# A change to a kernel

A Trainium2 kernel in raw Bass. Each change is traced through the code before it is run; then its result is given, and at the end why.

## The inputs

From the reference program:

~~~python
D_MODEL = 2048
BATCH = 1
SEQ = 256
DEPTH = 1
GRID_W = 64
N_META = 16
EPS = 1e-6
NEG_INF = -1e30
NA_HEADS = 8
NA_HEAD_DIM = 128
NA_WIN_ROWS = 8
NA_WIN_COLS = 16
NA_COL_BLOCK = 16
NA_KEY_COLS = NA_COL_BLOCK + NA_WIN_COLS
MLA_HEADS = 8
MLA_Q_RANK = 512
MLA_KV_RANK = 256
MLA_NOPE_DIM = 128
MLA_ROPE_DIM = 64
MLA_V_DIM = 128
MLA_QK_DIM = MLA_NOPE_DIM + MLA_ROPE_DIM
ROPE_THETA = 10000.0
Q_BLOCK = 128
D_FF = 5632
CONV_W = 3
NA_WIDTH = NA_HEADS * NA_HEAD_DIM
MLA_WIDTH = MLA_HEADS * MLA_V_DIM
D_MIX = NA_WIDTH + MLA_WIDTH
IN_COLS = 3 * NA_WIDTH + MLA_Q_RANK + MLA_KV_RANK + MLA_ROPE_DIM
IN_SPLITS = [NA_WIDTH, 2 * NA_WIDTH, 3 * NA_WIDTH, 3 * NA_WIDTH + MLA_Q_RANK, 3 * NA_WIDTH + MLA_Q_RANK + MLA_KV_RANK]
CONV_WIDTH = 3
CONV_GROUPS = 8
D_CONV = D_MODEL // 2
HGRN_HEADS = 8
HGRN_DK = 128
HGRN_DV = (D_MODEL // 2) // HGRN_HEADS
D_HGRN_K = HGRN_HEADS * HGRN_DK
D_HGRN_V = HGRN_HEADS * HGRN_DV
CHUNK = 64
N_MOD = 6
D_IN = sum(SPLITS)
def setup_inputs(seed=0):
    out = dict(first_inputs(seed))
    for name, value in second_inputs(seed + 1).items():
        if name != "x":
            out[name + "_2"] = value
    return out
def setup_inputs(seed=0):
    import zlib
    import numpy as np
    out = dict(_drawn_inputs(seed))
    spreads = {}
    factors = {'conv_b': 8.0,
     'b_ada_2': 3.462,
     'norm_mix_g_2': 8.0,
     'lb_param_2': 39.951,
     'gnorm_g_2': 200.0,
     'norm_ffn_g_2': 64.0,
     'norm_final_g_2': 21.337}
    for name, (base, spread) in spreads.items():
        noise = np.random.default_rng([zlib.crc32(name.encode()), seed]).standard_normal(out[name].shape)
        drawn = base * np.exp(spread * noise) if base else spread * noise
        out[name] = __import__('jax').numpy.asarray(drawn.astype(out[name].dtype))
    for name, factor in factors.items():
        out[name] = (out[name] * factor).astype(out[name].dtype)
    return out
~~~

## The kernel

This version passes the check below. Parts that the changes do not touch are left out, as marked.

~~~python
from contextlib import ExitStack
import numpy as np
import concourse.bass as bass
from concourse import mybir
F32 = mybir.dt.float32
F32R = mybir.dt.float32r
ALU = mybir.AluOpType
ACT = mybir.ActivationFunctionType
AX = mybir.AxisListType
P = 128
D = 2048
KD = D // P
# ... lines 13 to 83 left out
NGC = 3
# ... lines 85 to 93 left out
def make_plan():
# ... lines 95 to 97 left out
    def add(key, w, k0, nk, c0, ncols, operand, t0, t1, tiles=PAIR, banks=None):
# ... lines 99 to 116 left out
    add(("ckv", 0), "w_in", 0, 16, 3584, 256, X0, 0, T)
# ... lines 118 to 130 left out
    def ffn(b, wg, wu, wd, gate_x, up_x):
        for f in range(2):
            for g in range(HALF // 2):
                add((b, "gate", f, g), wg, 0, 16, 128 * (HALF * f + 2 * g), 256, *gate_x, PAIR, [0, 1])
                add((b, "up", f, g), wu, 0, 16, 128 * (HALF * f + 2 * g), 256, *up_x, PAIR, [2, 3])
# ... lines 136 to 201 left out
    for _ in range(n):
        yield
def emit(gen):
    for _ in gen:
        pass
MLA_ACT = ["a1", "a2", "a3", "sk", "sq", "vt", "ex0", "pt0", "ex1", "pt1", "ex2", "pt2", "out"]
MLA_DVE = ["n2", "rk", "rq", "n3", "n4", "ra", "rc", "rt", "mr0", "mx0", "rc0", "nm0", "mr1", "mx1", "rc1", "nm1", "mr2", "mx2", "rc2", "nm2"]
MLA_PE = ["rs", "rope", "vt", "s0", "pt0", "s1", "pt1", "s2", "pt2", "pv"]
NA_ACT = ["a1", "a3", "sk", "sq", "vt", "ex0", "pt0", "ex1", "pt1", "ex2", "pt2", "out"]
NA_DVE = ["rk", "rq", "n3", "mr0", "mx0", "rc0", "nm0", "mr1", "mx1", "rc1", "nm1", "mr2", "mx2", "rc2", "nm2"]
NA_PE = ["rs", "vt", "s0", "pt0", "s1", "pt1", "s2", "pt2", "pv"]
def event(names, name, n):
    return n * len(names) + names.index(name) + 1
NORM_CHUNKS = [16, 4, 2, 8, 8, 16, 16, 16]
NORM_SHIFT = [False, False, False, False, False, False, True, True]
NORM_SCALED = [16, 4, 2, 0, 0, 16, 16, 16]
NORM_X = [sum(NORM_SCALED[:n]) for n in range(9)]
NORM_HALF = [sum(NORM_SCALED[:n]) // 2 for n in range(9)]
NORM_Y = [sum(c // 2 for c, s in zip(NORM_CHUNKS[:n], NORM_SHIFT) if s) for n in range(9)]
N_IN, N_CQ, N_CKV, N_B, N_A, N_FFN1, N_MIX2, N_FFN2 = range(8)
PAIR_BASE = {N_CQ: 0, N_CKV: 2}
RAW_NORMS = [N_IN, N_FFN1, N_MIX2, N_FFN2]
RAW_KEY = {N_IN: ("cq", 0), N_FFN1: (1, "gate", 0, 0), N_MIX2: ("q", 0), N_FFN2: (2, "gate", 0, 0)}
RAW_T0 = {N_IN: Q0, N_FFN1: Q0, N_MIX2: 0, N_FFN2: 0}
RAW_T1 = {N_IN: T, N_FFN1: T, N_MIX2: T - Q0, N_FFN2: T - Q0}
RAW_SHARED = {N_IN: [], N_FFN1: [], N_MIX2: list(range(6, 16)), N_FFN2: []}
# ... lines 228 to 234 stand in the diff
            N_FFN1: [8 + i for i in range(16)],
            N_MIX2: [10, 11, 12, 14, 16, 18, 19, 20, 21, 21, 22, 23, 24, 24, 25, 26],
            N_FFN2: [8 + i for i in range(16)]}
SQ_COUNT = {N_B: 8, N_A: 8, N_FFN1: 16, N_MIX2: 16, N_FFN2: 16, 8: 16}
SQ_ORDER = [N_B, N_A, N_FFN1, N_MIX2, N_FFN2, 8]
H_PE = ["tr"] + [f"l{lv}" for lv in range(8)] + ["cr", "o", "ss"]
H_ACT = ["tvt", "tB", "tO", "tS", "rt"]
H_DVE = ["tk", "tR", "am", "qp0", "kp0", "cp0"]
for _lv in range(1, 7):
    H_DVE += [f"gr{_lv}", f"gq{_lv}", f"qp{_lv}", f"kp{_lv}", f"cp{_lv}"]
H_DVE += ["cp7", "gr7", "gq7", "t2", "t3", "rc", "gn", "mu"]
def build(nc, A, out):
    ctx = ExitStack()
    with ctx:
        base = (nc.sbuf_base + 31) // 32 * 32
# ... lines 250 to 261 left out
        def sem(name):
            return ctx.enter_context(nc.semaphore(name))
# ... lines 264 to 292 left out
        ps = [ctx.enter_context(nc.psum_tensor(f"ps{i}", [P, 512], F32)) for i in range(8)]
        PX = ps[4:8]
# ... lines 295 to 301 left out
        ckv = sb("ckv", [P, 2, T])
# ... lines 303 to 331 left out
        gct = [sb(f"gc{i}", [P, SEQ]) for i in range(NGC)]
# ... lines 333 to 386 left out
        def norm_src(n, i):
            if n == N_CQ:
                return cq[:, i, Q0:T]
            if n == N_CKV:
                return ckv[:, i, :]
# ... lines 392 to 396 left out
        def norm_dst(n, h, i):
            if n == N_FFN1:
                return slot(h, i)[:, NORM_T0[n]:T]
            return NORM_DST[n][:, h, i, NORM_T0[n]:T] if n < N_MIX2 else led(xs, h, i)
        def norm_gain(n, i):
            if n == N_MIX2:
                return one_sc[:, i:i + 1]
            if n == N_FFN2:
                return one_sc[:, 16 + i:17 + i]
            return V(["mix_g", "cq_g", "ckv_g", "mla_out_g", "na_out_g", "ffn_g"][n], i)
        def norm_shift(n, i):
            return mod[:, i:i + 1] if n == N_MIX2 else mod[:, 48 + i:49 + i]
# ... lines 409 to 412 left out
        def nx_bufs(n):
            return nx if n == N_B else nx + sqt
# ... lines 415 to 418 left out
        def raw_half(n, h, i):
            if n == N_IN:
                return raw_in[:, h, i, :]
            if n == N_MIX2:
# ... lines 423 to 428 left out
        def raw_shift(n, h):
            if n == N_MIX2:
# ... lines 431 to 433 left out
            m, c = (6, 0) if n == N_MIX2 else (8, 48)
            cols = [mod[:, c:c + m], mod[:, c + m:c + KD]]
            return [(x, y.unsqueeze(2).to_broadcast([P, k, META - Q0])) for x, y, k in zip(parts, cols, (m, KD - m))]
# ... lines 437 to 442 left out
        def shared_free(n, i):
            g = GEMMS[RAW_LAST[n]]
            if i % 8 == 7:
                return s_slab, g.slabs[i // 8] + 1
            before = sum(len([c for c in RAW_SHARED[m] if c % 8 != 7]) for m in RAW_NORMS[:RAW_NORMS.index(n)])
            return s_passed, before + len([c for c in RAW_SHARED[n] if c % 8 != 7 and c <= i])
        def shift_of(j):
            return small[:, 160 + j:161 + j]
        def last_use(key, j):
            g = GEMMS[key]
            return s_bank[g.banks[j]], g.use[j]
        SQ_ACT = {N_B: 0, N_A: 0, N_FFN1: 8, N_MIX2: 24, N_FFN2: 40, 8: 56}
        SQ_POOL = {N_B: 0, N_A: 0, N_FFN1: 5, N_MIX2: 18, N_FFN2: 31, 8: 44}
        s_h = [sem(f"h_landed{i}") for i in range(4)]
        s_vec, s_cst = sem("vec_landed"), sem("cst_landed")
        s_raw = [sem(f"raw_landed{i}") for i in range(NR)]
        s_hi, s_lo, s_slab = sem("slab_hi_split"), sem("slab_lo_split"), sem("slab_multiplied")
        s_part = sem("first_head_multiplied")
        s_bank = [sem(f"bank_read{b}") for b in range(4)]
        s_pa, s_pm, s_pd, s_pp = (sem(f"pair_{n}") for n in ("act_squared", "dve_squared", "added", "summed"))
        s_rs, s_rr = sem("root_taken"), sem("rstd_ready")
        s_nx, s_nh, s_ny = sem("norm_scaled"), sem("norm_hi"), sem("norm_shifted")
        s_nlv, s_nlp = sem("norm_lo_dve"), sem("norm_lo_pool")
        s_one, s_kp2, s_gq = sem("one_set"), sem("kpe_squared"), sem("gains_ready")
        s_krp, s_kr = sem("kpe_rotated"), sem("kpe_steps")
        s_lpe = [sem(f"lane_pe{i}") for i in range(4)]
        s_lact = [sem(f"lane_act{i}") for i in range(4)]
        s_ldve = [sem(f"lane_dve{i}") for i in range(4)]
        s_pad = sem("rotary_padded")
        s_vz = sem("value_rows_zeroed")
        s_rh, s_rl, s_passed = (sem(f"raw_{n}") for n in ("hi", "lo", "chunk_multiplied"))
        s_shh, s_shl = sem("shift_hi"), sem("shift_lo")
        s_f2, s_fadd, s_fsum = sem("first_squared"), sem("first_squares_added"), sem("first_summed")
        s_gain_in = sem("mix_gain_landed")
        s_back = [sem(f"slab{i}_back_landed") for i in range(2)]
        s_fi = sem("first_input_shifted")
        s_ah, s_al, s_ob = sem("heads_raw_hi"), sem("heads_raw_lo"), sem("out_scaled")
        s_sv, s_gs, s_fs = sem("shift_kept"), sem("first_gate_scaled"), sem("first_forget_sigmoid")
        s_ft, s_fq, s_fu = sem("first_gate_taps"), sem("first_silu_multiplied"), sem("first_gate_silu")
        s_cst2 = sem("rest_of_cst_landed")
# ... lines 483 to 561 left out
        def tensor_program(pe):
            lanes = Lanes()
            ada_done = [0]
            def gemm_raw(n, key, sums=None):
                g = GEMMS[key]
                t0, t1 = RAW_T0[n], RAW_T1[n]
                if key == ("ckv", 0):
                    t0 = 0
                if key == (1, "up", 0, 0):
                    t0 = 16
                for j, b in enumerate(g.banks):
                    if g.use[j] > 1:
                        pe.wait_ge(s_bank[b], g.use[j] - 1)
                if NORM_SHIFT[n]:
                    pe.wait_ge(s_shl, 2 if n == N_MIX2 else 4)
                for i in g.slabs:
                    _, _, k0, nk, _, ncols = SLABS[i]
                    h = wh[i % NS][:, 0:nk * ncols].rearrange("p (c n) -> p c n", c=nk)
                    l = wl[i % NS][:, 0:nk * ncols].rearrange("p (c n) -> p c n", c=nk)
                    for c in range(nk):
                        k = k0 + c
                        if c == 0:
                            pe.wait_ge(s_lo, 2 * i + 1)
                        if c == nk // 2:
                            pe.wait_ge(s_lo, 2 * i + 2)
                        if sums is not None and k == SUMS_AT[n]:
                            sums(n)
                        pe.wait_ge(s_rl, raw_base(n) + k + 1)
                        xh, xl = raw_half(n, 0, k)[:, t0:t1], raw_half(n, 1, k)[:, t0:t1]
                        for j, (o, w) in enumerate(g.tiles):
                            dst = ps[g.banks[j]][0:w, 0:t1 - t0]
                            pe.matmul(dst, h[:, c, o:o + w], xh, start=(k == 0), stop=False)
                            pe.matmul(dst, h[:, c, o:o + w], xl, start=False, stop=False)
                            m = pe.matmul(dst, l[:, c, o:o + w], xh, start=False, stop=(k == KD - 1))
                        if c == nk - 1:
                            m.then_inc(s_slab, 1)
                        elif key == RAW_LAST[n] and k in RAW_SHARED[n]:
                            m.then_inc(s_passed, 1)
                        if c in ticks(nk):
                            lanes.pump(c == nk - 1 or c == nk // 2 - 1)
            def gemm(key, ready=None):
                g = GEMMS[key]
                n = g.t1 - g.t0
                for j, b in enumerate(g.banks):
                    if g.use[j] > 1:
                        pe.wait_ge(s_bank[b], g.use[j] - 1)
                for i in g.slabs:
                    _, _, k0, nk, _, ncols = SLABS[i]
                    last = i == g.slabs[-1]
                    h = wh[i % NS][:, 0:nk * ncols].rearrange("p (c n) -> p c n", c=nk)
                    l = wl[i % NS][:, 0:nk * ncols].rearrange("p (c n) -> p c n", c=nk)
                    for c in range(nk):
                        k = k0 + c
                        if c == 0:
                            pe.wait_ge(s_lo, 2 * i + 1)
                        if c == nk // 2:
                            pe.wait_ge(s_lo, 2 * i + 2)
                        if ready is not None:
                            ready(k)
                        end = last and c == nk - 1
                        for j, (o, w) in enumerate(g.tiles):
                            dst = ps[g.banks[j]][0:w, 0:n]
                            pe.matmul(dst, h[:, c, o:o + w], moving(g, 0, k), start=(k == 0), stop=False)
                            pe.matmul(dst, h[:, c, o:o + w], moving(g, 1, k), start=False, stop=False)
                            m = pe.matmul(dst, l[:, c, o:o + w], moving(g, 0, k), start=False, stop=end)
                            if c == nk - 1 and j == len(g.tiles) - 1:
                                m.then_inc(s_slab, 1)
                        if c in ticks(nk):
                            lanes.pump(c == nk - 1 or c == nk // 2 - 1)
# ... lines 631 to 657 left out
            def normed(n):
                def ready(k):
                    if k % 2:
                        pe.wait_ge(s_nlp, NORM_HALF[n] + k // 2 + 1)
                    else:
                        pe.wait_ge(s_nlv, NORM_HALF[n] + k // 2 + 1)
                return ready
# ... lines 665 to 668 left out
            def pair_sums(n):
                pairs = NORM_CHUNKS[n] // 2
                bufs = pair_bufs(n)
# ... lines 672 to 674 left out
                for i in range(pairs):
                    pe.wait_ge(s_pd, PAIR_BASE[n] + i + 1)
                    pe.matmul(PX[2][:, 0:m], ones, bufs[i % len(bufs)][0][:, 0:m], start=(i == 0), stop=(i == pairs - 1)).then_inc(s_pp, 1)
            def square_sums(n):
                m = T - (NORM_T0[n] if n < 8 else 16)
                who = "b" if n == N_B else "a"
                count, bufs, bank = SQ_COUNT[n], sq_bufs(n), PX[2]
# ... lines 682 to 687 left out
                pe.matmul(bank[:, 0:m], ones, bufs[(count - 3) % len(bufs)][:, 0:m], start=False, stop=False)
                pe.wait_ge(s_sq[who], SQ_ACT[n] + count)
                pe.matmul(bank[:, 0:m], ones, bufs[(count - 2) % len(bufs)][:, 0:m], start=False, stop=True).then_inc(s_ss, 1)
# ... lines 691 to 799 left out
            gemm_raw(N_IN, ("cq", 0))
            gemm_raw(N_IN, ("cq", 1), first_sums)
            gemm_raw(N_IN, ("ckv", 0))
            lanes.start("latent", latent())
            gemm(("kpe", 0), normed(N_IN))
            lanes.start("key_rope", key_rope())
            for o in ORDER:
                p = int(o[1])
                if o[0] == "m":
                    lanes.drain("latent", "key_rope")
                    gemm_by_head(("qup", p), normed(N_CQ) if p == 0 else None)
                    lanes.reach(LAST_SCORES, "mla0", "mla1")
                    gemm_by_head(("kvup", p), normed(N_CKV) if p == 0 else None)
# ... lines 813 to 832 left out
                if g == 0:
                    lanes.drain("fin_b")
            lanes.drain("na0", "na1")
            for g in range(8):
                gemm(("outa", g), heads_ready(N_A) if g == 0 else None)
                if g == 0:
                    lanes.drain("fin_a")
            def ffn(b):
                for f in range(2):
                    for g in range(HALF // 2):
                        n = N_FFN1 if b == 1 else N_FFN2
                        if f == 0 and g == 0:
                            if b == 2:
                                lanes.stop("ada")
                            gemm_raw(n, (b, "gate", f, g), square_sums)
# ... lines 848 to 860 stand in the diff
                    def hidden(k):
                        pe.wait_ge(s_hidl, 2 * HALF * (b - 1) + HALF * f + k + 1)
                    for g in range(8):
                        gemm((b, "down", f, g), hidden if g == 0 else None)
                        if b == 1 and f == 1 and g == 0:
                            mod_until(8)
            ffn(1)
            def hgrn(p):
                bA, bB = PX[1], PX[2]
                S = set_of(p)
                hq, hi_, hk = S["q"], S["i"], S["k"]
                hA = hi_[:, :, :].rearrange("p a (b c) -> p (a b) c", b=2)
                for j in range(2):
                    pe.wait_ge(*(last_use(("i", p), j) if p else (s_fi, j + 1)))
                if p == 0:
                    pe.wait_ge(s_rs, N_MIX2 + 1)
# ... lines 877 to 922 left out
            for p in range(4):
                for n in "qfig":
                    if p == 0 and n != "g":
                        gemm_raw(N_MIX2, (n, p), square_sums if n == "q" else None)
                    else:
                        gemm((n, p), normed(N_MIX2) if p == 0 else None)
# ... lines 929 to 958 left out
                    mod_until(20)
            ffn(2)
            square_sums(8)
        def gpsimd_program(pool):
            lanes = Lanes()
            ada_done = [0]
            def gemm(key):
                for i in GEMMS[key].slabs:
                    nk = SLABS[i][3]
                    for c in sorted(ticks(nk)):
                        lanes.pump(c == nk - 1 or c == nk // 2 - 1)
            def norm_lows(n):
                t0 = NORM_T0[n]
                m = T - t0
                bufs = nx_bufs(n)
# ... lines 974 to 985 stand in the diff
            def squares(n, i):
                who = "b" if n == N_B else "a"
                count, bufs = SQ_COUNT[n], sq_bufs(n)
                m = T - (NORM_T0[n] if n < 8 else 16)
                if 1 <= i < count - 2:
                    pool.wait_ge(s_sq[who], SQ_ACT[n] + i + 1)
                    if i > 1:
                        pool.wait_ge(s_sp[who], SQ_POOL[n] + i - 1)
                    acc = sq_acc(n)[:, 0:m]
                    pool.tensor_tensor(acc, acc, bufs[(i - 1) % len(bufs)][:, 0:m], ALU.add).then_inc(s_sp[who], 1)
            def latent():
                yield from pause(4)
                yield from norm_lows(N_CQ)
                yield from pause(2)
                yield from norm_lows(N_CKV)
# ... lines 1001 to 1068 left out
            lanes.start("norm", norm_lows(N_IN))
            for key in (("cq", 0), ("cq", 1), ("ckv", 0)):
# ... lines 1071 to 1100 left out
            for g in range(8):
                gemm(("outa", g))
                for j in range(2):
                    squares(N_FFN1, 2 * g + j)
            def ffn(b):
                for f in range(2):
                    for g in range(HALF // 2):
# ... lines 1108 to 1110 left out
                        gemm((b, "gate", f, g))
                        gemm((b, "up", f, g))
# ... lines 1113 to 1119 left out
                    for g in range(8):
                        gemm((b, "down", f, g))
                        for j in range(2):
                            if f == 1:
                                squares(N_MIX2 if b == 1 else 8, 2 * g + j)
                        if b == 1 and f == 1 and g == 0:
                            mod_until(8)
            lanes.start("norm", norm_lows(N_FFN1), front=True)
            ffn(1)
            lanes.start("norm", norm_lows(N_MIX2), front=True)
# ... lines 1130 to 1151 left out
            for g in range(8):
# ... lines 1153 to 1155 left out
                for j in range(2):
                    squares(N_FFN2, 2 * g + j)
                if g == 4:
                    mod_until(20)
            lanes.start("norm", norm_lows(N_FFN2), front=True)
# ... lines 1161 to 1166 left out
        def scalar_program(act):
# ... lines 1168 to 1182 left out
            def gemm(key):
                for i in GEMMS[key].slabs:
                    nk = SLABS[i][3]
                    split(2 * (i + 2) + 1)
                    for c in range(nk):
                        if c in ticks(nk):
                            lanes.pump(c == nk - 1 or c == nk // 2 - 1)
                        if c == nk // 2 - 1:
                            split(2 * (i + 3))
# ... lines 1192 to 1214 left out
            def pair_squares(n):
                bufs = pair_bufs(n)
                m = T - NORM_T0[n]
                for i in range(NORM_CHUNKS[n] // 2):
                    if n == N_CQ and i == 0:
# ... lines 1220 to 1222 left out
                        act.wait_ge(s_slab, done(("ckv", 0)))
                    if n == N_CKV:
                        for j in range(2):
                            act.wait_ge(*last_use(("ckv", 0), j))
                    if i >= len(bufs):
                        act.wait_ge(s_pp, PAIR_BASE[n] + i - len(bufs) + 1)
                    act.activation(bufs[i % len(bufs)][0][:, 0:m], norm_src(n, 2 * i), ACT.Square).then_inc(s_pa, 1)
            def first_his(chunks):
                for i in chunks:
                    act.wait_ge(s_h[i // 4], 16)
                    raw_his(N_IN, [i])
            def first_squares(chunks):
                for i in chunks:
                    act.activation(first[i][:, :], norm_src(N_IN, i), ACT.Square).then_inc(s_f2, 1)
# ... lines 1237 to 1239 left out
            def raw_shift_hi(n):
                act.wait_ge(s_mod, 4 if n == N_MIX2 else 16)
                for x, c in raw_shift(n, 0):
                    act.activation(x, c, ACT.Copy).then_inc(s_shh, 1)
            def root(n):
                m = T - (NORM_T0[n] if n < 8 else 16)
                if n == N_IN:
                    act.wait_ge(s_fsum, 1)
                elif n in PAIR_BASE:
                    act.wait_ge(s_pp, PAIR_BASE[n] + NORM_CHUNKS[n] // 2)
                else:
                    act.wait_ge(s_ss, SQ_ORDER.index(n) + 1)
                if n:
                    act.wait_ge(s_nx, NORM_X[n])
                act.activation(root_of(n)[:, 0:m], PX[2][:, 0:m], ACT.Sqrt, bias=eps, scale=1.0 / (NORM_D[n] if n < 8 else D)).then_inc(s_rs, 1)
            def norm_his(n, slab_done):
                t0 = NORM_T0[n]
                m = T - t0
# ... lines 1258 to 1267 stand in the diff
                    yield from pause(SCALE_AT[n][0] + 2 - ROOT_AT[n])
                for i in range(count):
                    x = nx_bufs(n)[i % len(nx_bufs(n))][:, 0:m]
                    h = norm_dst(n, 0, i)
                    act.wait_ge(s_nx, NORM_X[n] + i + 1)
                    if n in RAW_NORMS and i in RAW_SHARED[n]:
                        act.wait_ge(*shared_free(n, i))
                    if NORM_SHIFT[n]:
# ... lines 1276 to 1284 stand in the diff
                count, bufs = SQ_COUNT[n], sq_bufs(n)
                m = T - (NORM_T0[n] if n < 8 else 16)
                act.wait_ge(source_sem, value)
                if i == 0:
                    act.activation(sq_acc(n)[:, 0:m], src, ACT.Square).then_inc(s_sq[who], 1)
                else:
                    if i > len(bufs):
                        act.wait_ge(s_sp[who], SQ_POOL[n] + i - len(bufs))
                    act.activation(bufs[(i - 1) % len(bufs)][:, 0:m], src, ACT.Square).then_inc(s_sq[who], 1)
            def latent():
                pair_squares(N_CQ)
                yield from pause(3)
                root(N_CQ)
                pair_squares(N_CKV)
                yield
                yield from norm_his(N_CQ, 0)
# ... lines 1301 to 1304 left out
            def finish(n, slab_done, *after):
# ... lines 1306 to 1308 left out
                for i in range(8):
                    act.activation(norm_dst(n, 0, i), norm_src(n, i), ACT.Copy, scale=norm_gain(n, i)).then_inc(s_ah, 1)
# ... lines 1311 to 1321 left out
            def attend(lane, PE_EV, DVE_EV, n, dst, keys_of):
# ... lines 1323 to 1331 left out
                for j, (o, w) in enumerate(QT):
# ... lines 1333 to 1340 left out
                    act.activation(p_, src, ACT.Exp, bias=cc[0:w, 0:1], scale=sc, accum_out=cc[0:w, 1:2]).then_inc(s_lact[lane], 1)
# ... lines 1342 to 1355 left out
            def rstds(lane, PE_EV, n, size):
# ... lines 1357 to 1359 left out
                act.activation(r[:, :], bank[:, 0:T], ACT.Sqrt, bias=eps, scale=1.0 / size).then_inc(s_lact[lane], 1)
                act.activation(rq, bank[:, 400:403], ACT.Sqrt, bias=eps, scale=1.0 / size).then_inc(s_lact[lane], 1)
# ... lines 1362 to 1406 left out
            lanes.start("norm", norm_his(N_IN, 0))
            gemm(("cq", 0))
            gemm(("cq", 1))
            gemm(("ckv", 0))
# ... lines 1411 to 1417 left out
            for o in ORDER:
                p = int(o[1])
                if o[0] == "m":
                    lanes.drain("latent")
                    def query_out(j):
                        if p == 0 and j == 0:
                            act.wait_ge(s_nx, NORM_X[N_CKV + 1])
# ... lines 1425 to 1460 left out
            for g in range(8):
# ... lines 1462 to 1464 left out
                for j in range(2):
                    squares(N_FFN1, 2 * g + j, H[:, 2 * g + j, 14:T], s_ob, 16 + 2 * g + j + 1)
                raw_his(N_FFN1, RAW_LAG[N_FFN1].get(g, []))
# ... lines 1468 to 1472 left out
            def ffn(b):
                gc_use = 2 * HALF * (b - 1)
                for f in range(2):
                    for g in range(HALF // 2):
                        gate, up = (b, "gate", f, g), (b, "up", f, g)
                        first_use = gc_use + HALF * f + 2 * g
                        def silu():
                            yield
                            for j in range(2):
                                if f == 0 and g < 2:
                                    act.wait_ge(s_ft, 2 * g + j + 1)
                                else:
                                    act.wait_ge(*last_use(gate, j))
                                gc = gct[(first_use + j) % NGC]
                                act.activation(gc[:, :], gc[:, :], ACT.Silu).then_inc(s_silu, 1)
                        gemm(gate)
                        act.wait_ge(s_slab, done(gate))
                        for j in range(2):
                            u = first_use + j
                            gc, src = gct[u % NGC], ps[j]
# ... lines 1493 to 1495 left out
                            if f == 0 and g < 2:
                                act.wait_ge(*last_use(gate, j))
                            if b == 1:
                                if f == 0 and g < 2:
                                    src = ssq["ab"[j]]
                                act.activation(gc[:, :], src[:, 2:258], ACT.Identity, bias=V("cb", n), scale=V("cw1", n)).then_inc(s_gca, 1)
                            elif f == 0 and g < 2:
                                act.activation(gc[:, :], gc[:, :], ACT.Silu, bias=shift_of(4 * g + j)).then_inc(s_fu, 1)
                            else:
                                s, _ = last_use(gate, j)
                                act.activation(gc[:, :], src[:, 0:256], ACT.Silu).then_inc(s, 1)
                        if b == 1:
                            lanes.start("silu", silu(), slow=True, front=True)
                        gemm(up)
                        lanes.drain("silu")
                        for j in range(2):
                            u = first_use + j
                            act.wait_ge(*last_use(up, j))
# ... lines 1514 to 1516 left out
                    for g in range(8):
                        gemm((b, "down", f, g))
                        for j in range(2):
                            if f == 1:
                                c = 2 * g + j
                                squares(N_MIX2 if b == 1 else 8, c, H[:, c, 16:T], *last_use((b, "down", 1, g), j))
                        if b == 1 and f == 1:
                            if g == 1:
                                act.wait_ge(s_gain, 2)
                                raw_shift_hi(N_MIX2)
                            raw_his(N_MIX2, RAW_LAG[N_MIX2].get(g, []))
# ... lines 1528 to 1532 left out
            lanes.start("norm", norm_his(N_FFN1, done(("outa", 7))), front=True)
            ffn(1)
            lanes.start("norm", norm_his(N_MIX2, 0), front=True)
            def hgrn(p):
# ... lines 1537 to 1553 left out
                act.activation(flat(hR), bA[:, :], ACT.Sqrt, bias=eps, scale=1.0 / 128).then_inc(s_hact, 1)
# ... lines 1555 to 1559 left out
            for p in range(4):
                for n in "qfig":
# ... lines 1562 to 1566 left out
                    for j in range(2):
                        src, dst = ps[GEMMS[key].banks[j]][:, 0:SEQ], set_of(p)[n][:, j, :]
                        s, _ = last_use(key, j)
                        if p == 0 and n == "q":
                            act.wait_ge(*last_use(key, j))
                            act.activation(dst, ssq["ab"[j]][:, 0:SEQ], ACT.Sigmoid, bias=shift_of(j)).then_inc(s_sig, 1)
                        elif n == "i" and p:
                            act.activation(dst, src, ACT.Copy).then_inc(s, 1)
                        elif n == "i":
                            act.wait_ge(*last_use(key, j))
                            act.activation(dst, ssq["ab"[j]][:, 0:SEQ], ACT.Identity, bias=shift_of(4 + j)).then_inc(s_fi, 1)
                        elif p == 0 and n == "f":
                            act.wait_ge(*last_use(key, j))
                            act.activation(dst, ssq["ab"[j]][:, 0:SEQ], ACT.Sigmoid, bias=shift_of(2 + j)).then_inc(s_fs, 1)
# ... lines 1581 to 1611 left out
            for gs in [(g,) for g in range(6)] + [(6, 7)]:
                for g in gs:
                    if g >= 2:
                        act.wait_ge(s_mg, 2 * (g - 2) + 2)
                    for n, buf in zip(("ga", "gb"), sgbuf[g % 2]):
# ... lines 1617 to 1634 left out
            for g in range(8):
                gemm(("wo", g))
                for j in range(2):
                    squares(N_FFN2, 2 * g + j, H[:, 2 * g + j, 16:T], *last_use(("wo", g), j))
                if g == 5:
                    act.wait_ge(s_gain, 4)
                    raw_shift_hi(N_FFN2)
                raw_his(N_FFN2, RAW_LAG[N_FFN2].get(g, []))
                if g == 0:
                    ready_sqrt()
            lanes.start("norm", norm_his(N_FFN2, done(("wo", 7))), front=True)
# ... lines 1646 to 1649 left out
        def vector_program(dve):
# ... lines 1651 to 1653 left out
            def split(upto):
                while halves[0] < min(upto, 2 * len(SLABS)):
# ... lines 1656 to 1659 left out
                    dve.tensor_tensor(wl[i % NS][:, part], raw[i % NR][:, part], wh[i % NS][:, part].bitcast(F32), ALU.subtract).then_inc(s_lo, 1)
                    halves[0] += 1
            def gemm(key):
                for i in GEMMS[key].slabs:
                    nk = SLABS[i][3]
                    split(2 * (i + 2) + 1)
                    for c in range(nk):
                        if c in ticks(nk):
                            lanes.pump(c == nk - 1 or c == nk // 2 - 1)
                        if c == nk // 2 - 1:
                            split(2 * (i + 3))
            def pair_squares(n):
                bufs = pair_bufs(n)
                m = T - NORM_T0[n]
                pairs = NORM_CHUNKS[n] // 2
                def add(i):
                    x, x1 = bufs[i % len(bufs)]
# ... lines 1677 to 1679 left out
                for i in range(pairs):
# ... lines 1681 to 1685 left out
                    if n == N_CKV:
                        for j in range(2):
                            dve.wait_ge(*last_use(("ckv", 0), j))
                    if i >= len(bufs):
                        dve.wait_ge(s_pd, PAIR_BASE[n] + i - len(bufs) + 1)
                    dve.tensor_tensor(bufs[i % len(bufs)][1][:, 0:m], c, c, ALU.mult).then_inc(s_pm, 1)
# ... lines 1692 to 1694 left out
            def raw_lows(n, chunks):
                for i in chunks:
                    dve.wait_ge(s_rh, raw_base(n) + i + 1)
                    dve.scalar_tensor_tensor(out=raw_body(n, 1, i), in0=raw_src(n, i), scalar=norm_gain(n, i), in1=raw_body(n, 0, i).bitcast(F32),
                                             op0=ALU.mult, op1=ALU.subtract).then_inc(s_rl, 1)
            def raw_shift_lo(n):
                dve.wait_ge(s_shh, 2 if n == N_MIX2 else 4)
                for (x, c), (h, _) in zip(raw_shift(n, 1), raw_shift(n, 0)):
                    dve.tensor_tensor(x, c, h.bitcast(F32), ALU.subtract).then_inc(s_shl, 1)
# ... lines 1704 to 1706 left out
            def keep_shift(key, j, to):
                dve.tensor_copy(shift_of(to), ps[GEMMS[key].banks[j]][:, 0:1]).then_inc(s_sv, 1)
# ... lines 1709 to 1719 left out
            def norm_scales(n):
                t0 = NORM_T0[n]
                m = T - t0
                count = NORM_CHUNKS[n]
                def low(i):
                    x = nx_bufs(n)[i % len(nx_bufs(n))][:, 0:m]
                    h, l = norm_dst(n, 0, i), norm_dst(n, 1, i)
                    dve.wait_ge(s_nh, NORM_X[n] + i + 1)
                    if NORM_SHIFT[n]:
                        dve.scalar_tensor_tensor(out=l, in0=x, scalar=norm_shift(n, i), in1=h.bitcast(F32), op0=ALU.add, op1=ALU.subtract).then_inc(s_nlv, 1)
                    else:
                        dve.tensor_tensor(l, x, h.bitcast(F32), ALU.subtract).then_inc(s_nlv, 1)
                if n in RAW_NORMS:
                    yield from pause(ROOT_AT[n])
                    reciprocal(n)
                    if n == N_IN:
# ... lines 1736 to 1738 left out
                if n:
                    dve.wait_ge(s_nlp, NORM_HALF[n])
                    dve.wait_ge(s_nlv, NORM_HALF[n])
                for i in range(count):
                    if n in RAW_NORMS and i >= 4 and i % 2 == 0:
                        low(i - 4)
                    old = i - len(nx_bufs(n))
                    if old >= 0 and old % 2:
                        dve.wait_ge(s_nlp, NORM_HALF[n] + old // 2 + 1)
                    elif old >= 0:
                        dve.wait_ge(s_nlv, NORM_HALF[n] + old // 2 + 1)
                    x = nx_bufs(n)[i % len(nx_bufs(n))][:, 0:m]
                    dve.scalar_tensor_tensor(out=x, in0=norm_src(n, i), scalar=norm_gain(n, i), in1=rstd[:, 0:m], op0=ALU.mult, op1=ALU.mult).then_inc(s_nx, 1)
# ... lines 1752 to 1769 left out
            def finish(n, *after):
# ... lines 1771 to 1773 left out
                for i in range(8):
                    h = norm_dst(n, 0, i)
                    dve.wait_ge(s_ah, heads_base(n) + i + 1)
                    dve.scalar_tensor_tensor(out=norm_dst(n, 1, i), in0=norm_src(n, i), scalar=norm_gain(n, i), in1=h.bitcast(F32),
                                             op0=ALU.mult, op1=ALU.subtract).then_inc(s_al, 1)
# ... lines 1779 to 1799 left out
            def attend(lane, PE_EV, ACT_EV, DVE_EV, n, bias, keys_of):
# ... lines 1801 to 1804 left out
                for j, (o, w) in enumerate(QT):
# ... lines 1806 to 1809 left out
                    if bias is not None:
                        dve.scalar_tensor_tensor(out=p_, in0=src, scalar=sc, in1=bias(j), op0=ALU.mult, op1=ALU.add).then_inc(s_ldve[lane], 1)
# ... lines 1812 to 1859 left out
            def na(j, p):
                lane, n = j, p
                q, k, v = sets_of(2 * p + j, j)
                bias = na_bias[j]
                def bias_of(t):
                    return bias[:, t, :] if t < 2 else bias[0:META - Q0, 0, 0:META]
# ... lines 1866 to 1915 left out
            for q in range(4):
                raw_lows(N_IN, range(4 * q, 4 * q + 4))
                split(q + 1)
            dve.wait_ge(s_vec, 16)
            lanes.start("norm", norm_scales(N_IN))
# ... lines 1921 to 1923 left out
            gemm(("ckv", 0))
            dve.wait_ge(s_slab, done(("ckv", 0)))
            for j in range(2):
                unscaled(("ckv", 0), j, T, ckv[:, j, :])
# ... lines 1928 to 1938 left out
            for o in ORDER:
                p = int(o[1])
                if o[0] == "m":
                    lanes.drain("latent", "key_rope")
                    if p == 0:
                        dve.wait_ge(s_kr, 4)
                        dve.wait_ge(s_nx, NORM_X[N_CKV + 1])
# ... lines 1946 to 1966 left out
            def bounds():
                dve.tensor_tensor(lbm, V("lb0", 0, 8), V("lb1", 0, 8), ALU.max).then_inc(s_bd, 1)
                dve.wait_ge(s_bd, 1)
                dve.tensor_tensor(lbe0, V("lb0", 0, 8), lbm, ALU.subtract).then_inc(s_bd, 1)
                dve.tensor_tensor(lbe1, V("lb1", 0, 8), lbm, ALU.subtract).then_inc(s_bd, 1)
# ... lines 1972 to 1994 left out
            for g in range(8):
# ... lines 1996 to 2008 left out
                raw_lows(N_FFN1, RAW_LAG[N_FFN1].get(g, []))
            def ffn(b):
                gc_use = 2 * HALF * (b - 1)
                for f in range(2):
                    for g in range(HALF // 2):
                        gate, up = (b, "gate", f, g), (b, "up", f, g)
# ... lines 2015 to 2018 left out
                        gemm(gate)
                        if f == 0 and g < 2:
                            dve.wait_ge(s_slab, done(gate))
                            dve.wait_ge(s_rr, (N_FFN1 if b == 1 else N_FFN2) + 1)
                            for j in range(2):
                                if b == 1:
                                    if g:
                                        dve.wait_ge(s_ft, j + 1)
                                    unscaled(gate, j, T - Q0, ssq["ab"[j]][:, 0:T - Q0])
                                else:
                                    keep_shift(gate, j, 4 * g + j)
                                    dve.wait_ge(s_hidl, first_use + j - NGC + 1)
                                    unscaled(gate, j, SEQ, gct[(first_use + j) % NGC][:, :], META - Q0)
                        if b == 1:
                            for j in range(2):
                                u = first_use + j
                                n = HALF * f + 2 * g + j
                                gc, src = gct[u % NGC], ps[j]
                                s, _ = last_use(gate, j)
# ... lines 2038 to 2040 left out
                                dve.scalar_tensor_tensor(out=gc[:, :], in0=src[:, 1:257], scalar=V("cw0", n), in1=gc[:, :], op0=ALU.mult, op1=ALU.add).then_inc(s_gcd, 1)
                                dve.wait_ge(s_gcd, u + 1)
                                dve.scalar_tensor_tensor(out=gc[:, 0:255], in0=src[:, 3:258], scalar=V("cw2", n), in1=gc[:, 0:255], op0=ALU.mult, op1=ALU.add).then_inc(s, 1)
                        gemm(up)
                        if f == 0 and g == 1:
                            if b == 1:
                                lanes.start("ada", ada(), slow=True)
                            else:
                                lanes.resume("ada")
                        dve.wait_ge(s_slab, done(up))
                        for j in range(2):
                            u = first_use + j
                            gc = gct[u % NGC]
                            s, _ = last_use(up, j)
                            if b == 1:
                                dve.wait_ge(s_silu, u + 1)
                            elif f == 0 and g < 2:
                                dve.wait_ge(s_fu, 2 * g + j + 1)
                            else:
                                dve.wait_ge(*last_use(gate, j))
# ... lines 2061 to 2073 stand in the diff
                            dve.tensor_tensor(led(hid, 1, 2 * g + j), gc[:, :], led(hid, 0, 2 * g + j).bitcast(F32), ALU.subtract).then_inc(s_hidl, 1)
                    if b == 2 and f == 0:
                        mod_until(24)
                    for g in range(8):
                        gemm((b, "down", f, g))
                        dve.wait_ge(s_slab, done((b, "down", f, g)))
                        if b == 2:
                            dve.wait_ge(s_mod, 24)
                        for j in range(2):
                            c = 2 * g + j
                            if f == 1:
                                dve.wait_ge(*last_use((b, "down", 0, g), j))
                            residual((b, "down", f, g), j, c, 16, mod[:, 80 + c:81 + c] if b == 2 else None)
                        if b == 1 and f == 1 and g == 0:
                            mod_until(8)
                            gain_of(0, "mix2_g", 8)
                            dve.wait_ge(s_gain, 2)
                        if b == 1 and f == 1:
                            if g == 1:
                                raw_shift_lo(N_MIX2)
                            raw_lows(N_MIX2, RAW_LAG[N_MIX2].get(g, []))
            lanes.start("norm", norm_scales(N_FFN1), front=True)
            ffn(1)
            lanes.start("norm", norm_scales(N_MIX2), front=True)
            dve.wait_ge(s_mkp, 1)
            def hgrn(p):
# ... lines 2100 to 2163 left out
                for n in range(2):
                    dve.wait_ge(s_ohh, 2 * p + n + 1)
                    dve.tensor_tensor(oo[:, 1, 2 * p + n, :], hQ[:, n, :], oo[:, 0, 2 * p + n, :].bitcast(F32), ALU.subtract).then_inc(s_ohl, 1)
# ... lines 2167 to 2170 left out
            for p in range(4):
                for n in "qfig":
                    key = (n, p)
                    gemm(key)
                    if p == 0 and n == "q":
                        dve.wait_ge(s_slab, done(key))
                        dve.wait_ge(s_rr, N_MIX2 + 1)
                        for j in range(2):
                            keep_shift(key, j, j)
                            unscaled(key, j, SEQ, ssq["ab"[j]][:, 0:SEQ], META - Q0)
                    if p == 0 and n == "f":
                        dve.wait_ge(s_slab, done(key))
                        for j in range(2):
                            keep_shift(key, j, 2 + j)
                            dve.wait_ge(s_fq, j + 1)
                            unscaled(key, j, SEQ, ssq["ab"[j]][:, 0:SEQ], META - Q0)
                    if p == 0 and n == "i":
                        dve.wait_ge(s_slab, done(key))
                        for j in range(2):
                            keep_shift(key, j, 4 + j)
                            dve.wait_ge(s_fs, j + 1)
                            unscaled(key, j, SEQ, ssq["ab"[j]][:, 0:SEQ], META - Q0)
                    for j in range(2):
# ... lines 2194 to 2198 left out
                        elif n == "q" and p == 0:
                            sig += 1
                            dve.wait_ge(s_sig, sig)
                            dve.scalar_tensor_tensor(out=d, in0=ssq["ab"[j]][:, 0:SEQ], scalar=shift_of(j), in1=d, op0=ALU.add, op1=ALU.mult).then_inc(s_fq, 1)
# ... lines 2203 to 2208 left out
            for p in range(4):
# ... lines 2210 to 2224 left out
                for j in range(2):
# ... lines 2226 to 2231 left out
                    dve.tensor_tensor(conv[:, 1, c, :], y, conv[:, 0, c, :].bitcast(F32), ALU.subtract).then_inc(s_ocl, 1)
# ... lines 2233 to 2235 left out
            def merged_low(c):
                dve.wait_ge(s_mgh, c + 1)
                dve.tensor_tensor(led(xs, 1, c), merged[:, c, :], led(xs, 0, c).bitcast(F32), ALU.subtract).then_inc(s_mgl, 1)
# ... lines 2239 to 2271 left out
            for g in range(8):
# ... lines 2273 to 2284 left out
                if g == 5:
                    raw_shift_lo(N_FFN2)
                raw_lows(N_FFN2, RAW_LAG[N_FFN2].get(g, []))
            lanes.start("norm", norm_scales(N_FFN2), front=True)
# ... lines 2289 to 2335 left out
~~~

## The check

Each version is built for the chip and then run in the instruction-level simulator with its race detector on. The run must end, and the outputs must be finite and agree with the reference within bounds. A version can fail by a data race, a semaphore race, a deadlock, NaN or inf, wrong values, a read of memory that it has not written, or a refusal by the build. The simulator fills memory that was never written with NaN and refuses most reads of bytes that still belong to an earlier tile.

## Change 1, to the kernel above

~~~diff
--- before.py
+++ after.py
@@ -228,7 +228,7 @@
 RAW_LAG = {N_FFN1: {g: ([2 * g - 2, 2 * g - 1] if g < 7 else [12, 13, 14, 15]) for g in range(1, 8)},
            N_MIX2: {g: ([2 * g - 2, 2 * g - 1] if g < 7 else [12, 13, 14, 15]) for g in range(1, 8)},
            N_FFN2: {5: [0, 1, 2, 3, 4, 5], 6: [6, 7, 8, 9, 10, 11], 7: [12, 13, 14, 15]}}
-RAW_LAST = {N_IN: ("ckv", 0), N_FFN1: (1, "gate", 0, 1), N_MIX2: ("i", 0), N_FFN2: (2, "gate", 0, 1)}
+RAW_LAST = {N_IN: ("ckv", 0), N_FFN1: (1, "gate", 0, 1), N_MIX2: ("i", 0), N_FFN2: (2, "up", 0, 1)}
 SUMS_AT = {N_IN: 10, N_FFN1: 8, N_MIX2: 8, N_FFN2: 8}
 ROOT_AT = {N_IN: 12, N_FFN1: 5, N_MIX2: 5, N_FFN2: 5}
 SCALE_AT = {N_IN: [13, 13, 14, 15, 15, 16, 17, 17, 18, 19, 19, 20, 21, 21, 22, 23],
@@ -848,13 +848,14 @@
                             gemm_raw(n, (b, "up", f, g))
                         elif f == 0 and g == 1:
                             gemm_raw(n, (b, "gate", f, g))
-                            gemm((b, "up", f, g), normed(n))
                             if b == 1:
+                                gemm((b, "up", f, g), normed(n))
                                 lanes.start("ada", ada(), slow=True)
                             else:
+                                gemm_raw(n, (b, "up", f, g))
                                 lanes.resume("ada")
                         else:
-                            gemm((b, "gate", f, g))
+                            gemm((b, "gate", f, g), normed(n) if b == 2 and f == 0 and g == 2 else None)
                             gemm((b, "up", f, g))
                     if b == 2 and f == 0:
                         mod_until(24)
@@ -974,12 +975,12 @@
                 if n in RAW_NORMS:
                     yield from pause(SCALE_AT[n][1] + 3)
                 for i in range(1, NORM_CHUNKS[n], 2):
+                    pool.wait_ge(s_nh, NORM_X[n] + i + 1)
+                    x, h = bufs[i % len(bufs)][:, 0:m], norm_dst(n, 0, i).bitcast(F32)
                     if NORM_SHIFT[n]:
+                        pool.tensor_scalar(x, x, norm_shift(n, i), None, ALU.add).then_inc(s_ny, 1)
                         pool.wait_ge(s_ny, NORM_Y[n] + i // 2 + 1)
-                    else:
-                        pool.wait_ge(s_nh, NORM_X[n] + i + 1)
-                    pool.tensor_tensor(norm_dst(n, 1, i), bufs[i % len(bufs)][:, 0:m],
-                                       norm_dst(n, 0, i).bitcast(F32), ALU.subtract).then_inc(s_nlp, 1)
+                    pool.tensor_tensor(norm_dst(n, 1, i), x, h, ALU.subtract).then_inc(s_nlp, 1)
                     yield from paced(n, i)
                     if n in RAW_NORMS and i + 1 < KD:
                         yield from paced(n, i + 1)
@@ -1258,10 +1259,6 @@
                 count = NORM_CHUNKS[n]
                 if slab_done:
                     act.wait_ge(s_slab, slab_done)
-                def shifted(i):
-                    if NORM_SHIFT[n] and i % 2:
-                        x = nx_bufs(n)[i % len(nx_bufs(n))][:, 0:m]
-                        act.activation(x, x, ACT.Identity, bias=norm_shift(n, i)).then_inc(s_ny, 1)
                 if n in RAW_NORMS:
                     yield from pause(ROOT_AT[n])
                     root(n)
@@ -1276,9 +1273,6 @@
                         act.activation(h, x, ACT.Identity, bias=norm_shift(n, i)).then_inc(s_nh, 1)
                     else:
                         act.activation(h, x, ACT.Copy).then_inc(s_nh, 1)
-                    if i % 2 and NORM_SHIFT[n]:
-                        act.wait_ge(s_nh, NORM_X[n] + i + 1)
-                    shifted(i)
                     yield from paced(n, i)
             def squares(n, i, src, source_sem, value):
                 who = "b" if n == N_B else "a"
@@ -2061,13 +2055,15 @@
                             if f == 0 and g == 0 and b == 1:
                                 dve.tensor_tensor(gc[:, :], gc[:, :], rstd[:, 16 - Q0:T - Q0], ALU.mult).then_inc(s_gs, 1)
                                 dve.wait_ge(s_gs, j + 1)
-                            if f == 0 and g == 0 and b == 2:
+                            if f == 0 and g < 2 and b == 2:
                                 x = ssq["ab"[j]][:, 0:SEQ]
-                                keep_shift(up, j, 2 + j)
+                                keep_shift(up, j, 4 * g + 2 + j)
+                                if g:
+                                    dve.wait_ge(*last_use((b, "up", 0, 0), j))
                                 dve.tensor_tensor(x, ps[2 + j][:, META - Q0:T - Q0], rstd[:, 0:SEQ], ALU.mult).then_inc(s_gs, 1)
-                                dve.wait_ge(s_gs, 2 + j + 1)
-                                dve.wait_ge(s_sv, 8 + j + 1)
-                                dve.scalar_tensor_tensor(out=gc[:, :], in0=x, scalar=shift_of(2 + j), in1=gc[:, :], op0=ALU.add, op1=ALU.mult).then_inc(s, 1)
+                                dve.wait_ge(s_gs, 2 + 2 * g + j + 1)
+                                dve.wait_ge(s_sv, 8 + 4 * g + j + 1)
+                                dve.scalar_tensor_tensor(out=gc[:, :], in0=x, scalar=shift_of(4 * g + 2 + j), in1=gc[:, :], op0=ALU.add, op1=ALU.mult).then_inc(s, 1)
                             else:
                                 dve.tensor_tensor(gc[:, :], ps[2 + j][:, 0:256], gc[:, :], ALU.mult).then_inc(s, 1)
                             dve.wait_ge(s_hidh, u + 1)
~~~

### Trace

1. Hunks in order.
- `RAW_LAST[N_FFN2]` becomes `(2, "up", 0, 1)`.
- Tensor: for b=2, up(0,1) becomes `gemm_raw` on banks 2 and 3, and gate(0,2) takes `normed(n)`.
- Pool `norm_lows`: waits on `s_nh`, adds the shift into x in place, counts `s_ny`, then subtracts.
- Scalar `norm_his`: `shifted` goes, with its call and the `s_nh` wait before it.
- Vector: the raw up path now covers g=0 and g=1, with new `shift_of` slots 6 and 7, `ssq` reuse, and new `s_gs` and `s_sv` thresholds.

2. `RAW_LAST`. Does a count move? In `gemm_raw`, `s_passed` is incremented only for `k in RAW_SHARED[n]`, and `RAW_SHARED[N_FFN2]` is `[]`. `shared_free` is reached in the printed `norm_his` only under the same membership test. For N_FFN2 no printed count moves. Uses of the name in left-out lines cannot be judged.

3. Raw up(0,1) on the PE. `t0, t1` are 0 and T-Q0. The code has META 16, SEQ 256 and slices `14:T`, so T=272, Q0=14 and the width is 258, inside one 512-column bank. Key `(1, "up", 0, 0)` does not match, so t0 stays 0. The columns are 0-1 shift and 2-257 sequence. Chunk k=0 has `start=True`; the l·xh matmul at k=15 stops. The last chunk of each slab gives `s_slab` one increment, as `gemm` did, and the `s_bank` entry wait is the same. `s_rl` up to `raw_base+16` was already reached by gate(0,0). The shift columns were covered by its `s_shl` wait for 4.

4. Can the raw halves be overwritten during the longer read? Norm output goes to `led(xs, h, i)`. The raw halves are written during wo 5 to 7, while wo still multiplies xs and the norm waits for `done(("wo", 7))`, so the two regions are separate. The hid writes of g=1 follow DVE's `wait_ge(s_slab, done(up))`. The hid writes of g=0 could already overlap gate(0,1)'s raw reads in the passing order, so that pair was already subject to the race detector. The raw buffer's exact address is left out. No printed line gives a new writer.

5. gate(0,2) with `normed`. Who else reads the normed xs? up(0,1) used to wait for it; now the first reader is gate(0,2). For even k it waits for `s_nlv` to reach `NORM_HALF+k/2+1`, for odd k `s_nlp` likewise; k=0 and k=1 each need the first count and k=15 needs the eighth. up(0,2) follows on the same in-order PE, so its reads are covered. Could this hang? The lane pumps on Act, DVE and Pool stay at their places. Previously DVE's own lows had to be issued before its wait on `done(up(0,1))`, and Pool's lows had to need nothing behind that wait, or the passing version would have stuck there. The PE now needs them later, and up(0,1) depends on less. The norm lane does not wait for gate(0,2). No cycle appears.

6. Pool, first trip for N_MIX2, i=1: wait `s_nh` at `NORM_X+2`. Act's h write, which reads x, is complete, so writing x in place cannot hit that read. The add increments `s_ny` to 1; the wait is `NORM_Y+0+1` = 1. That wait orders the same-engine read, which the Trainium skill on GPSIMD asks for only across cores; here it exists in any case. At i=15 the count and wait are 8. N_FFN2 starts at `NORM_Y`=8: 9 at i=1, 16 at i=15. Only Pool now increments `s_ny`.

7. Is the shift column visible to Pool? Act reads the same `norm_shift(n, i)` before the `s_nh` increment, after `s_mod` waits of 4 and 16 in `raw_shift_hi`. Pool's `s_nh` wait follows Act's in-order progress, so the order passes through. The operands are SBUF tiles and a [P,1] scalar, with no PSUM: legal on Pool. The value h = x+shift, low = (x+shift)-h is unchanged arithmetic.

8. x reuse: DVE waits `s_nlp` for an odd old buffer. That increment sits on the subtraction, after the add by the `s_ny` wait. Even chunks are not touched by Pool. Non-shift norms keep wait `s_nh` followed by the subtraction.

9. Waits removed on Act. The dropped `s_nh` wait protected Act's second access to x only. Act's next chunk writes another h and waits for its own `s_nx`. Later Act squares into the sq buffers wait on `last_use` of down or wo groups. The PE reached those only after `s_nlp` completed, so Pool's accesses to x precede them.

10. Vector counts. `keep_shift` gives 6 in q, f, i, then gate g=0 makes 8, up g=0 makes 10, gate g=1 makes 12, up g=1 makes 14. The waits are `8+4g+j+1`: 9, 10, 13, 14. All agree and need the right write. `s_gs`: b=1 gives 2; g=0 gives 3, 4; g=1 gives 5, 6; waits `2+2g+j+1` are 3, 4, 5, 6. Act's `s_fu` goes 1 to 4 and is waited at `2g+j+1`, so gc holds the silu.

11. `ssq` at g=1: the earlier reader is the g=0 product, which increments `s`, the bank semaphore that `last_use((b, "up", 0, 0), j)` names. The new wait closes write-after-read. Square sums of N_FFN2 were read before `s_rr`. Squares of norm 8 come after down groups. Does the resumed ada lane use `ssq`? N_MIX2 squares already share time with ada work around `mod_until(8)`, so nothing printed suggests it.

12. Slots `shift_of(6)` and `shift_of(7)` are `small[:, 166:168]`. The passing code reached column 165. The width of `small` and any other tenant of these columns are left out. The printed order writes them by `keep_shift`, then waits `s_sv`, then reads. The bank columns read, `META-Q0:T-Q0` = 2:258, match step 3, and `rstd[:, 0:SEQ]` is the g=0 operand.

13. Forecast: every count, wait and column that is printed agrees. The riskiest new access is Pool's in-place add into x. `pool.wait_ge(s_nh, NORM_X[n] + i + 1)` before it and the `s_ny` wait after it close that access. The remaining risk lies in the unseen layout of `small` and unseen users of `RAW_LAST`. The version is expected to pass.

Verdict before the run: it passes the check (chance of passing: 84 in 100).

### Result

The version passed the check. It also gave the right result on a Trainium2 chip.

## Why change 1 passed

A near version was refused by the build:

~~~text
ValueError: I-25655: Engine Pool is invalid for TensorScalarPtr instruction. Must be DVE. A scalar_tensor_tensor runs only on the Vector engine (DVE), and the compiler refuses the program. Use nc.vector.scalar_tensor_tensor
  line 969, in gemm: lanes.pump(c == nk - 1 or c == nk // 2 - 1)
  line 186, in pump: self.step(self.quick)
  line 177, in step: got = next(g, "end")
  line 980, in norm_lows: pool.scalar_tensor_tensor(out=norm_dst(n, 1, i), in0=x, scalar=norm_shift(n, i), in1=h,
~~~

From that version to this one:

~~~diff
--- before.py
+++ after.py
@@ -218,4 +218,5 @@
 NORM_X = [sum(NORM_SCALED[:n]) for n in range(9)]
 NORM_HALF = [sum(NORM_SCALED[:n]) // 2 for n in range(9)]
+NORM_Y = [sum(c // 2 for c, s in zip(NORM_CHUNKS[:n], NORM_SHIFT) if s) for n in range(9)]
 N_IN, N_CQ, N_CKV, N_B, N_A, N_FFN1, N_MIX2, N_FFN2 = range(8)
 PAIR_BASE = {N_CQ: 0, N_CKV: 2}
@@ -461,5 +462,5 @@
         s_pa, s_pm, s_pd, s_pp = (sem(f"pair_{n}") for n in ("act_squared", "dve_squared", "added", "summed"))
         s_rs, s_rr = sem("root_taken"), sem("rstd_ready")
-        s_nx, s_nh = sem("norm_scaled"), sem("norm_hi")
+        s_nx, s_nh, s_ny = sem("norm_scaled"), sem("norm_hi"), sem("norm_shifted")
         s_nlv, s_nlp = sem("norm_lo_dve"), sem("norm_lo_pool")
         s_one, s_kp2, s_gq = sem("one_set"), sem("kpe_squared"), sem("gains_ready")
@@ -978,8 +979,7 @@
                     x, h = bufs[i % len(bufs)][:, 0:m], norm_dst(n, 0, i).bitcast(F32)
                     if NORM_SHIFT[n]:
-                        pool.scalar_tensor_tensor(out=norm_dst(n, 1, i), in0=x, scalar=norm_shift(n, i), in1=h,
-                                                  op0=ALU.add, op1=ALU.subtract).then_inc(s_nlp, 1)
-                    else:
-                        pool.tensor_tensor(norm_dst(n, 1, i), x, h, ALU.subtract).then_inc(s_nlp, 1)
+                        pool.tensor_scalar(x, x, norm_shift(n, i), None, ALU.add).then_inc(s_ny, 1)
+                        pool.wait_ge(s_ny, NORM_Y[n] + i // 2 + 1)
+                    pool.tensor_tensor(norm_dst(n, 1, i), x, h, ALU.subtract).then_inc(s_nlp, 1)
                     yield from paced(n, i)
                     if n in RAW_NORMS and i + 1 < KD:
~~~

The change moves the odd chunks' shift from the Scalar engine to Pool. The easiest place to break was the instruction chosen there. The near version fused add and subtract in `pool.scalar_tensor_tensor(out=norm_dst(n, 1, i), in0=x, scalar=norm_shift(n, i), in1=h, ...)`. The message states the deciding rule: a `scalar_tensor_tensor` runs only on the Vector engine, so the build refused it. This version splits the work into `pool.tensor_scalar(x, x, norm_shift(n, i), None, ALU.add)` and `pool.tensor_tensor(norm_dst(n, 1, i), x, h, ALU.subtract)`, which the build accepted.

The split creates an in-place write and a read of x on one engine. `pool.wait_ge(s_ny, NORM_Y[n] + i // 2 + 1)` orders them: `NORM_Y` is 0 for N_MIX2 and 8 for N_FFN2, so the waits run 1 to 8 and 9 to 16, one per increment. `pool.wait_ge(s_nh, NORM_X[n] + i + 1)` puts the write after Scalar's read of x.

On the Vector side the second raw up group agrees too. `s_sv` reaches 13 and 14 and `s_gs` 5 and 6 where they are awaited, and `dve.wait_ge(*last_use((b, "up", 0, 0), j))` frees `ssq` before its rewrite.

The trace in hindsight. The forecast was right. Steps 6, 7 and 10 decided it: the `s_ny` counts, operands "legal on Pool", and the `s_sv` and `s_gs` thresholds all recount. Step 7 gave SBUF placement and a [P,1] scalar as its grounds but did not test which instruction kinds Pool accepts, the point on which the near version was refused. Steps 4, 11 and 12 rested in part on left-out lines: the raw buffer's address, the ada lane's use of `ssq`, and the width and tenants of `small`. Step 2 left unseen uses of `RAW_LAST` open. The pass settles these doubts for the check, and the chip run gave the right result.

To carry over. When an elementwise step moves to Pool, check that Pool accepts that very instruction, since `scalar_tensor_tensor` is Vector-only by the build's message. If it is split into an in-place write and a read, recount the semaphore between them over every norm that uses it.
